# A change to a kernel

A Trainium2 kernel in Tile for eight cores. Each change is traced through the code before it is run; then its result is given, and at the end why.

## The reference

~~~python
import jax, jax.numpy as jnp
from jax import lax
import numpy as np
D_MODEL = 2048
BATCH = 1
SEQ = 256
DEPTH = 1
CHUNK = 64
POOL_WINDOWS = (2, 4, 8, 16)
POOL_WIDTH = D_MODEL // 2
POOL_GROUP = POOL_WIDTH // len(POOL_WINDOWS)
RET_HEADS = 8
RET_QK_DIM = 128
RET_V_DIM = 256
RET_QK_WIDTH = RET_HEADS * RET_QK_DIM
RET_V_WIDTH = RET_HEADS * RET_V_DIM
D_FF = 5632
CONV_WIDTH = 3
ROPE_BASE = 10000.0
RMS_EPS = 1e-6
GN_EPS = 1e-5
IN_SPLITS = (POOL_WIDTH, RET_QK_WIDTH, RET_QK_WIDTH, RET_V_WIDTH, RET_V_WIDTH, D_MODEL, D_MODEL)
IN_WIDTH = POOL_WIDTH + 2 * RET_QK_WIDTH + 2 * RET_V_WIDTH + 2 * D_MODEL
kernel_name = "hybrid_pool_retention_convglu_block"
def rmsnorm(x, g):
    xf = x.astype(jnp.float32)
    y = xf * lax.rsqrt(jnp.mean(xf * xf, axis=-1, keepdims=True) + RMS_EPS)
    return (y * g.astype(jnp.float32)).astype(x.dtype)
def pool_branch(p, w_group, scale):
    B, T, _ = p.shape
    pf = p.astype(jnp.float32)
    csum = jnp.pad(jnp.cumsum(pf, axis=1), ((0, 0), (1, 0), (0, 0)))
    t = jnp.arange(T)
    means = []
    for gi, w in enumerate(POOL_WINDOWS):
        cg = csum[:, :, gi * POOL_GROUP:(gi + 1) * POOL_GROUP]
        upper = cg[:, 1:]
        lower = jnp.take(cg, jnp.maximum(t + 1 - w, 0), axis=1)
        cnt = jnp.minimum(t + 1, w).astype(jnp.float32)
        means.append((upper - lower) / cnt[None, :, None])
    pooled = jnp.concatenate(means, axis=-1) - pf
    pooled = pooled.reshape(B, T, len(POOL_WINDOWS), POOL_GROUP)
    mixed = jnp.einsum('btgc,gcd->btgd', pooled, w_group.astype(jnp.float32))
    mixed = mixed.reshape(B, T, POOL_WIDTH) * scale.astype(jnp.float32)
    return mixed.astype(p.dtype)
def rotary(x):
    T, d = x.shape[1], x.shape[-1]
    half = d // 2
    inv = ROPE_BASE ** (-jnp.arange(half, dtype=jnp.float32) / half)
    ang = jnp.arange(T, dtype=jnp.float32)[:, None] * inv[None, :]
    cos = jnp.cos(ang)[None, :, None, :]
    sin = jnp.sin(ang)[None, :, None, :]
    x1, x2 = x[..., :half], x[..., half:]
    return jnp.concatenate([x1 * cos - x2 * sin, x2 * cos + x1 * sin], axis=-1)
def retention(q, k, v):
    B, T, H, dk = q.shape
    dv = v.shape[-1]
    N = T // CHUNK
    log_g = jnp.log(1.0 - 2.0 ** (-5.0 - jnp.arange(H, dtype=jnp.float32)))
    j = jnp.arange(CHUNK, dtype=jnp.float32)
    intra_decay = jnp.exp(jnp.abs(j[:, None] - j[None, :])[None] * log_g[:, None, None])
    q_decay = jnp.exp((j + 1.0)[:, None] * log_g[None, :])
    k_decay = jnp.exp((CHUNK - 1.0 - j)[:, None] * log_g[None, :])
    chunk_decay = jnp.exp(CHUNK * log_g)
    qc = q.reshape(B, N, CHUNK, H, dk)
    kc = k.reshape(B, N, CHUNK, H, dk)
    vc = v.reshape(B, N, CHUNK, H, dv)
    scores = jnp.einsum('bnihd,bnjhd->bnhij', qc, kc) * intra_decay[None, None]
    intra = jnp.einsum('bnhij,bnjhe->bnihe', scores, vc)
    def step(state, inp):
        qn, kn, vn = inp
        cross = jnp.einsum('bihd,bhde->bihe', qn * q_decay[None, :, :, None], state)
        state = state * chunk_decay[None, :, None, None] + jnp.einsum(
            'bjhd,bjhe->bhde', kn * k_decay[None, :, :, None], vn)
        return state, cross
    s0 = jnp.zeros((B, H, dk, dv), jnp.float32)
    _, cross = lax.scan(step, s0, (qc.swapaxes(0, 1), kc.swapaxes(0, 1), vc.swapaxes(0, 1)))
    out = intra + cross.swapaxes(0, 1)
    return out.reshape(B, T, H, dv)
def retention_branch(q, k, v, g, gn_gain):
    B, T, _ = q.shape
    qf = rotary(q.astype(jnp.float32).reshape(B, T, RET_HEADS, RET_QK_DIM))
    kf = rotary(k.astype(jnp.float32).reshape(B, T, RET_HEADS, RET_QK_DIM)) * (RET_QK_DIM ** -0.5)
    vf = v.astype(jnp.float32).reshape(B, T, RET_HEADS, RET_V_DIM)
    o = retention(qf, kf, vf)
    mu = jnp.mean(o, axis=-1, keepdims=True)
    var = jnp.mean(jnp.square(o - mu), axis=-1, keepdims=True)
    o = (o - mu) * lax.rsqrt(var + GN_EPS)
    o = o.reshape(B, T, RET_V_WIDTH) * gn_gain.astype(jnp.float32)
    return (jax.nn.silu(g.astype(jnp.float32)) * o).astype(q.dtype)
def conv_glu(h, w_up, conv_w, conv_b, w_down):
    ug = h @ w_up
    gate, up = ug[..., :D_FF], ug[..., D_FF:]
    gate = lax.conv_general_dilated(
        gate, conv_w[:, None, :].astype(gate.dtype), window_strides=(1,),
        padding=((CONV_WIDTH - 1, 0),), dimension_numbers=('NWC', 'WIO', 'NWC'),
        feature_group_count=D_FF) + conv_b
    return (jax.nn.silu(gate) * up) @ w_down
def setup_float32(seed: int = 0) -> dict:
    key = jax.random.key(0)
    ks = jax.random.split(key, 16)
    f32 = jnp.float32
    def w(k, shape, fan_in):
        return jax.random.normal(k, shape, f32) * (fan_in ** -0.5)
    def gain(k, shape):
        return 1.0 + 0.02 * jax.random.normal(k, shape, f32)
    return {
        "x": jax.random.normal(ks[0], (BATCH, SEQ, D_MODEL), f32),
        "norm_mix": gain(ks[1], (DEPTH, D_MODEL)),
        "w_in": w(ks[2], (DEPTH, D_MODEL, IN_WIDTH), D_MODEL),
        "w_pool_group": w(ks[3], (DEPTH, len(POOL_WINDOWS), POOL_GROUP, POOL_GROUP), POOL_GROUP),
        "pool_scale": gain(ks[4], (DEPTH, POOL_WIDTH)),
        "w_pool_proj": w(ks[5], (DEPTH, POOL_WIDTH, D_MODEL), POOL_WIDTH),
        "ret_gn_gain": gain(ks[6], (DEPTH, RET_V_WIDTH)),
        "w_ret_proj": w(ks[7], (DEPTH, RET_V_WIDTH, D_MODEL), RET_V_WIDTH),
        "w_out": w(ks[8], (DEPTH, D_MODEL, D_MODEL), D_MODEL),
        "norm_ffn": gain(ks[9], (DEPTH, D_MODEL)),
        "w_up": w(ks[10], (DEPTH, D_MODEL, 2 * D_FF), D_MODEL),
        "conv_w": w(ks[11], (DEPTH, CONV_WIDTH, D_FF), CONV_WIDTH),
        "conv_b": 0.02 * jax.random.normal(ks[12], (DEPTH, D_FF), f32),
        "w_down": w(ks[13], (DEPTH, D_FF, D_MODEL), D_FF),
        "norm_final": gain(ks[14], (D_MODEL,)),
    }
def reference_float32(x, norm_mix, w_in, w_pool_group, pool_scale, w_pool_proj, ret_gn_gain,
              w_ret_proj, w_out, norm_ffn, w_up, conv_w, conv_b, w_down, norm_final):
    split_idx = np.cumsum(IN_SPLITS)[:-1].tolist()
    h = x
    for l in range(DEPTH):
        u = rmsnorm(h, norm_mix[l])
        z = u @ w_in[l]
        p, q, k, v, g_ret, g_pool_br, g_ret_br = jnp.split(z, split_idx, axis=-1)
        y_pool = pool_branch(p, w_pool_group[l], pool_scale[l]) @ w_pool_proj[l]
        y_ret = retention_branch(q, k, v, g_ret, ret_gn_gain[l]) @ w_ret_proj[l]
        merged = jax.nn.sigmoid(g_pool_br) * y_pool + jax.nn.sigmoid(g_ret_br) * y_ret
        h = h + merged @ w_out[l]
        h = h + conv_glu(rmsnorm(h, norm_ffn[l]), w_up[l], conv_w[l], conv_b[l], w_down[l])
    return rmsnorm(h, norm_final)
_drawn_inputs = setup_float32
def setup_float32(seed=0):
    import zlib
    import numpy as np
    out = dict(_drawn_inputs(seed))
    spreads = {}
    factors = {'norm_mix': 3.345,
     'pool_scale': 22.078,
     'ret_gn_gain': 26.801,
     'norm_ffn': 13.707,
     'conv_b': 20.036,
     'norm_final': 7.745}
    for name, (base, spread) in spreads.items():
        noise = np.random.default_rng([zlib.crc32(name.encode()), seed]).standard_normal(out[name].shape)
        drawn = base * np.exp(spread * noise) if base else spread * noise
        out[name] = __import__('jax').numpy.asarray(drawn.astype(out[name].dtype))
    for name, factor in factors.items():
        out[name] = (out[name] * factor).astype(out[name].dtype)
    return out
def setup_inputs():
    return {k: jnp.asarray(v).astype(jnp.bfloat16) for k, v in setup_float32(0).items()}
def reference(**inputs):
    out = reference_float32(**{k: v.astype(jnp.float32) for k, v in inputs.items()})
    return jax.tree.map(lambda v: v.astype(jnp.bfloat16), out)
~~~

## The kernel

This version passes the check below. Parts that the changes do not touch are left out, as marked.

~~~python
import math
import numpy as np
import ml_dtypes
import concourse.bass as bass
import concourse.tile as tile
from concourse import mybir
from concourse.libnrt import PhysicalAddress, get_dma_mask_from_physical, logical_to_physical_core_id
F32 = mybir.dt.float32
I32 = mybir.dt.int32
BF16 = mybir.dt.bfloat16
ALU = mybir.AluOpType
ACTF = mybir.ActivationFunctionType
N_CORES = 8
GROUPS = [list(range(N_CORES))]
T = 256
D = 2048
KD = D // 128
HEADS = 8
CHUNK = 64
D_FF = 5632
FF = D_FF // N_CORES
NJ = FF // 128
FT = FF - 128 * NJ
POOL_WINDOWS = (2, 4, 8, 16)
WMAX = POOL_WINDOWS[-1]
EPS = 1e-6
GN_EPS = 1e-5
ALL = ("core_a", "core_b", "hbm")
COLS = ("hbm", "core_a", "core_b")
def input_shard_spec():
    return {
        "w_pool_group": (None, ("core_a", "core_b"), None, "hbm"),
        "pool_scale": (None, ALL),
        "w_pool_proj": (None, None, ALL),
        "ret_gn_gain": (None, ALL),
        "w_ret_proj": (None, None, ALL),
        "x": (None, None, "hbm"),
        "norm_mix": (None, "hbm"),
        "w_out": (None, None, COLS),
        "norm_ffn": (None, COLS),
        "conv_w": (None, None, ALL),
        "conv_b": (None, ALL),
        "w_down": (None, None, COLS),
    }
def _tables():
    bf = ml_dtypes.bfloat16
    half = 64
    inv = (10000.0 ** (-np.arange(half, dtype=np.float32) / half)).astype(np.float32)
    ang = np.arange(T, dtype=np.float32)[:, None] * inv[None, :]
    cs = np.stack([np.cos(ang), np.sin(ang)], axis=1).astype(np.float32)
    cs = cs.reshape(2, 128, 2, half).transpose(1, 0, 2, 3).copy()
    t = np.arange(T)
    same = (t[:, None] // CHUNK) == (t[None, :] // CHUNK)
    earlier = (t[:, None] // CHUNK) < (t[None, :] // CHUNK)
    dec = []
    for h in range(HEADS):
        lg = np.log(1.0 - 2.0 ** (-5.0 - h))
        m = np.where(same | earlier, np.exp(np.abs(t[:, None] - t[None, :]) * lg), 0.0)
        m = m * (128.0 ** -0.5)
        dec.append(m[0:128])
    dec = np.stack(dec).astype(bf)
    band = []
    for w in POOL_WINDOWS:
        s = t[:, None]
        tt = t[None, :]
        cnt = np.minimum(tt + 1, w)
        b = np.where((s <= tt) & (s > tt - w), 1.0 / cnt, 0.0) - (s == tt)
        band.append(np.concatenate([b[0:128, 0:128 + WMAX], b[128:256, 128:256]], axis=1))
    band = np.repeat(np.stack(band), 2, axis=0).astype(bf)
    return cs, dec, band
def kernel(tc: tile.TileContext, ins: dict, outs: list) -> None:
    nc = tc.nc
    PE, DVE, ACT, POOL, SP = nc.tensor, nc.vector, nc.scalar, nc.gpsimd, nc.sync
    cs_np, dec_np, band_np = _tables()
    cs_d = nc.inline_tensor(cs_np, name="rope_cs")
    dec_d = nc.inline_tensor(dec_np, name="decay")
    band_d = nc.inline_tensor(band_np, name="poolband")
    pid = nc.partition_id([mybir.EngineType.SP, mybir.EngineType.DVE])
    side = pid % 2
    out = outs[0]
    x = ins["x"]
    SYNC = mybir.DependencyInfo(mybir.DependencyClass.Sync, mybir.DependencyReason.DATA)
    with (
        tc.sbuf_pool(name="w", bufs=1) as wp,
        tc.sbuf_pool(name="sb", bufs=1) as sb,
        tc.sbuf_pool(name="tmp", bufs=2) as tmp,
        tc.psum_pool(name="mm", bufs=5) as pmm,
        tc.psum_pool(name="sm", bufs=3) as psm,
    ):
        def mmt(shape, dt=F32):
            return pmm.tile(shape, dt, name="mm", tag="mm")
        def smt(shape, dt=F32):
            return psm.tile(shape, dt, name="sm", tag="sm")
        def t1(shape, dt, name, tag=None):
            return sb.tile(shape, dt, name=name, tag=tag or name)
        def tt(shape, dt, name, tag=None):
            return tmp.tile(shape, dt, name=name, tag=tag or name)
        stream = []
        def load(out_, in_, after=(), q=None, win=2900):
            d = (q or SP).dma_start(out=out_, in_=in_)
            n_bytes, run = 2 if out_.dtype == BF16 else 4, 1
            run = n_bytes * out_.shape[-1]
            for e in out_.shape:
                n_bytes *= e
            ns = n_bytes / 330.0 * (max(1, 512 // run) if run < 512 else 1)
            ahead = 0
            for p, t in reversed(stream):
                ahead += t
                if ahead >= win:
                    tc.add_manual_dep(d.ins, p.ins.name, SYNC, reason="weight stream window")
                    break
            for o in after:
                tc.add_manual_dep(d.ins, o.ins.name, SYNC, reason="exchange goes first")
            stream.append((d, ns))
            return d
        identb = t1([128, 128], BF16, "identb")
        onesf = t1([128, 128], BF16, "onesf")
        onesb = t1([128, 1], BF16, "onesb")
        epsb = t1([128, 1], F32, "epsb")
        vmix = t1([8, 128], BF16, "vmix")
        vec = t1([32, 128], BF16, "vec")
        cs = t1([128, 2, 2, 64], F32, "cs")
        dec = t1([128, 256], BF16, "dec")
        band = t1([128, 256 + WMAX], BF16, "band")
        wg = t1([128, 2, 128], BF16, "wg")
        gfin = t1([128, 256], BF16, "gfin")
        xh = [t1([128, D // 2], BF16, f"xh{i}") for i in range(2)]
        xown = t1([128, 2, 256], BF16, "xown")
        wgp = wp.tile([128, 24, 256], BF16, name="wgp", tag="wgp")
        wgr, wpl = wgp[:, 0:KD], wgp[:, KD:24]
        wqkv = wp.tile([128, KD, 512], BF16, name="wqkv", tag="wqkv")
        wgate = wp.tile([128, KD, 512], BF16, name="wgate", tag="wgate")
        wpp = wp.tile([128, 8, 256], BF16, name="wpp")
        wrp = wp.tile([128, KD, 256], BF16, name="wrp")
        wo = wp.tile([128, KD, 256], BF16, name="wo")
        wu = wp.tile([128, KD, 2 * FF], BF16, name="wu")
        def w_in_v(a, n, col, width):
            row = side * 1024 + 128 * a if a < 8 else 1024 - side * 1024 + 128 * (a - 8)
            return ins["w_in"][0, bass.ds(row, 128 * n), bass.ds(col, width)].rearrange("(k p) n -> p k n", p=128)
        KG = 4
        def ksl(g, n=KG):
            return slice(n * g, n * g + n)
        load(xh[0][:], x[0, 0:128, :], win=9000)
        load(xh[1][:], x[0, 128:256, :], win=9000, q=ACT)
        ACT.dma_start(out=vmix[:], in_=ins["norm_mix"][0, :].rearrange("(k p) -> k p", p=128))
        POOL.memset(identb[:], 1.0)
        POOL.affine_select(out=identb[:], in_=identb[:], compare_op=ALU.is_equal, fill=0.0, base=0,
                           pattern=[[-1, 128]], channel_multiplier=1)
        def load_qkv(a, n, after=()):
            load(wqkv[:, a:a + n, 0:256], w_in_v(a, n, side * 1024 + (pid // 2) * 256 + 1024, 256), after=after)
            load(wqkv[:, a:a + n, 256:512], w_in_v(a, n, pid * 256 + 3072, 256), after=after)
        for a, n in ((0, 2), (2, 2), (4, 4)):
            load_qkv(a, n)
        wpp_v = ins["w_pool_proj"][0, :, :].rearrange("(k p) n -> p k n", p=128)
        wrp_v = ins["w_ret_proj"][0, :, :].rearrange("(k p) n -> p k n", p=128)
        wo_v = ins["w_out"][0, :, :].rearrange("(k p) n -> p k n", p=128)
        w_up_v = ins["w_up"][0, :, :].rearrange("(k p) n -> p k n", p=128)
        UPC = ((0, 256), (256, FF - 256))
        def load_gate(g, sides=(0, 1), after=()):
            for b in sides:
                load(wgate[:, ksl(g), 256 * b:256 * b + 256],
                     w_in_v(4 * g, 4, pid * 256 + (7168 + 2048 * b), 256), after=after)
        def load_up(h, g, sides=(0, 1), after=()):
            ks = ksl(g)
            for b in sides:
                c, n = UPC[h]
                load(wu[:, ks, FF * b + c:FF * b + c + n], w_up_v[:, ks, bass.ds(pid * FF + (D_FF * b + c), n)],
                     after=after)
        warm = t1([128, 256], BF16, "warm")
        DVE.memset(epsb[:], EPS)
        DVE.memset(onesb[:], 1.0)
        pre = t1([128, 1], F32, "pre")
        ACT.activation(pre[:], epsb[:], ACTF.Silu)
        POOL.memset(onesf[:], 1.0)
        def rsqrt(y, v):
            n = v.shape[1]
            yi = y.bitcast(I32)
            half = tt([128, n], F32, "nwh")
            t = tt([128, n], F32, "nwt")
            DVE.tensor_scalar(out=yi, in0=v.bitcast(I32), scalar1=1, scalar2=None, op0=ALU.logical_shift_right)
            DVE.tensor_scalar(out=half[:], in0=v, scalar1=-0.5, scalar2=None, op0=ALU.mult)
            DVE.tensor_scalar(out=yi, in0=yi, scalar1=-1, scalar2=0x5F3759DF, op0=ALU.mult, op1=ALU.add)
            for _ in range(2):
                for c in range(n):
                    DVE.scalar_tensor_tensor(out=t[:, c:c + 1], in0=y[:, c:c + 1], scalar=half[:, c:c + 1],
                                             in1=y[:, c:c + 1], op0=ALU.mult, op1=ALU.mult)
                for c in range(n):
                    DVE.scalar_tensor_tensor(out=y[:, c:c + 1], in0=t[:, c:c + 1], scalar=1.5,
                                             in1=y[:, c:c + 1], op0=ALU.add, op1=ALU.mult)
        def chip_core(arm, rank):
            there = arm.logical - arm.logical % N_CORES + rank
            pa = PhysicalAddress.from_phys(logical_to_physical_core_id(there, arm.node_id_4, trn_type="TRN2"))
            mask = get_dma_mask_from_physical(arm.pa.phys, pa.phys)
            return dict(pid=pa.pnc, routing_id=pa.rid, dma_engine_mask=mask), bin(mask).count("1")
        def pair_send(cc, sem, pieces):
            for arm in tc.SwitchCoreId([mybir.EngineType.Pool], n=128):
                to, inc = chip_core(arm, (arm.logical % N_CORES) ^ 1)
                for dst, src in pieces:
                    cc.remote_dma(dst(arm.logical % 2), src, remote_sem=sem, **to)
            return inc * len(pieces)
        gmix = t1([128, 8], F32, "gmix")
        uA = t1([128, 2, 8, 128], BF16, "uA")
# ... lines 203 to 209 left out
        def u(i, k):
            return uA[:, i, k, :] if k < 8 else uB[:, i, k - 8, :]
        def row_bcast(dst, rr):
            hi = tt([128, 128], BF16, "dhi")
            lo = tt([128, 128], BF16, "dlo")
            DVE.tensor_scalar(out=hi[:], in0=identb[:], scalar1=rr, scalar2=None, op0=ALU.mult)
            DVE.scalar_tensor_tensor(out=lo[:], in0=identb[:], scalar=rr, in1=hi[:], op0=ALU.mult, op1=ALU.subtract)
            pb = smt([128, 128])
            PE.matmul(pb[:], lhsT=onesf[:], rhs=hi[:], start=True, stop=False)
            PE.matmul(pb[:], lhsT=onesf[:], rhs=lo[:], start=False, stop=True)
            ACT.copy(dst, pb[:])
        mixall = t1([128, 8, T], BF16, "mixall")
        oall = t1([128, 2, KD, 128], BF16, "oall")
# ... lines 223 to 230 left out
        ) as cc:
            zA = [mmt([128, 512]) for _ in range(2)]
            zP = mmt([128, 2, 256])
            def za_mm(k0, k1, halves=(0, 1)):
                for k in range(k0, k1):
                    for i in halves:
                        PE.matmul(zA[i][:], lhsT=u(i, k), rhs=wqkv[:, k, :], start=(k == 0), stop=(k == KD - 1))
            with tc.manual_schedule(engines=ENG3):
                DVE.memset(warm[:], 0.0)
                pw = mmt([128, 256])
                for n in range(10):
                    PE.matmul(pw[:], lhsT=warm[:, 0:128], rhs=warm[:], start=True, stop=True)
                junk = t1([128, D // 2], BF16, "junk0", tag="mgall")
                ACT.activation(junk[:], xh[0][:], ACTF.Square, accum_out=ssx[:, 0:1])
                u_ops = []
                for i in range(2):
                    pd, pa = smt([128, 5, 128], BF16), mmt([128, 3, 128], BF16)
                    for k in (0, 1, 5, 6, 2, 3, 4, 7):
                        PE.transpose(pd[:, k, :] if k < 5 else pa[:, k - 5, :], xh[i][:, 128 * k:128 * k + 128],
                                     identb[:])
                    if i == 0:
                        pv = smt([128, 8], BF16)
                        PE.transpose(pv[:], vmix[:], identb[0:8, 0:8])
                        DVE.tensor_copy(gmix[:], pv[:])
                    for a, b in ((0, 2), (2, 5)):
                        DVE.tensor_tensor(
                            out=uA[:, i, a:b, :], in0=pd[:, a:b, :],
                            in1=gmix[:, a:b].unsqueeze(2).broadcast_to([128, b - a, 128]), op=ALU.mult)
                    for k in range(5, 8):
                        u_op = ACT.activation(uA[:, i, k, :], pa[:, k - 5, :], ACTF.Copy, scale=gmix[:, k:k + 1])
                    u_ops.append(u_op)
                    inc = pair_send(cc, cc.sems[i], [(lambda sd, i=i: uB[:, i], uA[:, i])])
                    cc.wait_inc(cc.sems[i], inc, acquire=[uB[:, i]])
                for g in range(2):
                    load(wpl[:, ksl(g), :], w_in_v(4 * g, 4, (pid // 2) * 256, 256), after=[u_ops[g]])
                for a, n in ((8, 2), (10, 2), (12, 2), (14, 2)):
                    load_qkv(a, n)
                load(cs[:], cs_d[:, :, :, :])
                load(band[:], band_d[bass.ds(pid, 1), :, :].rearrange("a p n -> p (a n)"))
                for g in range(4):
                    load(wgr[:, ksl(g), :], w_in_v(4 * g, 4, pid * 256 + 5120, 256), win=4500)
                    if g == 0:
                        load(dec[:], dec_d[bass.ds(pid, 1), :, :].rearrange("a p n -> p (a n)"))
                load(wg[:], ins["w_pool_group"][0, 0, :, :].rearrange("(p k) n -> p k n", k=2))
                load_gate(0)
                load_gate(1)
                junk = t1([128, D // 2], BF16, "junk1", tag="hall")
                DVE.scalar_tensor_tensor(out=junk[:], in0=xh[1][:], scalar=1.0, in1=xh[1][:], op0=ALU.mult,
                                         op1=ALU.mult, accum_out=ssx[:, 1:2])
                inc = pair_send(cc, cc.sems[2], [(lambda sd: ssxr[:], ssx[:])])
                cc.wait_inc(cc.sems[2], inc, acquire=[ssxr[:]])
                POOL.dma_start(out=vec[0:2, :], in_=ins["norm_ffn"][0, :].rearrange("(k p) -> k p", p=128))
                POOL.dma_start(out=vec[2:4, :], in_=ins["ret_gn_gain"][0, :].rearrange("(k p) -> k p", p=128))
                POOL.dma_start(out=vec[4:5, :], in_=ins["pool_scale"][:, :])
                POOL.dma_start(out=vec[5:20, :], in_=ins["conv_w"][0, :, 0:128 * NJ].rearrange("c (k p) -> c k p", p=128))
                POOL.dma_start(out=vec[20:25, :], in_=ins["conv_b"][0, 0:128 * NJ].rearrange("(k p) -> k p", p=128))
                POOL.dma_start(out=vec[25:28, 0:FT], in_=ins["conv_w"][0, :, 128 * NJ:FF])
                POOL.dma_start(out=vec[28:29, 0:FT], in_=ins["conv_b"][:, 128 * NJ:FF])
                for i in range(2):
                    DVE.tensor_copy(xown[:, i, :], xh[i][:, bass.ds((pid // 2) * 256, 256)])
                za_mm(0, 4, (0,))
                za_mm(0, 4, (1,))
                za_mm(4, 8)
                for k in range(8):
                    for i in range(2):
                        PE.matmul(zP[:, i, :], lhsT=u(i, k), rhs=wpl[:, k, :],
                                  start=(k == 0 and i == 0), stop=(k == 7 and i == 1))
                za_mm(8, 12)
                za_mm(12, KD, (0,))
                za_mm(12, KD, (1,))
                DVE.tensor_tensor(out=ssq[:], in0=ssx[:], in1=ssxr[:], op=ALU.add)
                DVE.tensor_scalar(out=ssq[:], in0=ssq[:], scalar1=1.0 / D, scalar2=EPS, op0=ALU.mult, op1=ALU.add)
                rsqrt(rx2[:], ssq[:])
            psb = []
            for i in range(2):
                pb = t1([128, 256], BF16, f"p{i}")
                ACT.activation(pb[:], zP[:, i, :], ACTF.Copy, scale=rx[i])
                psb.append(pb)
            with tc.manual_schedule(engines={mybir.EngineType.PE}):
                csr = t1([128, 2, 2, 64], F32, "csr")
                for i in range(2):
                    DVE.tensor_scalar(out=csr[:, i], in0=cs[:, i], scalar1=rx[i], scalar2=None, op0=ALU.mult)
                rots, vt, rot_ops = [], [], []
                for i in range(2):
                    q4 = zA[i][:, 0:256].rearrange("p (a h f) -> p a h f", a=2, h=2)
                    ta = tt([128, 2, 2, 64], F32, "rt1", tag="f1")
                    tb = tt([128, 2, 2, 64], F32, "rt2", tag="f2")
                    cosb = csr[:, i, 0, :].unsqueeze(1).broadcast_to([128, 4, 64])
                    sinb = csr[:, i, 1, :].unsqueeze(1).broadcast_to([128, 2, 64])
                    DVE.tensor_tensor(out=ta[:].rearrange("p a h f -> p (a h) f"),
                                      in0=zA[i][:, 0:256].rearrange("p (a f) -> p a f", a=4), in1=cosb, op=ALU.mult)
                    DVE.tensor_tensor(out=tb[:, :, 0, :], in0=q4[:, :, 1, :], in1=sinb, op=ALU.mult)
                    DVE.tensor_tensor(out=tb[:, :, 1, :], in0=q4[:, :, 0, :], in1=sinb, op=ALU.mult)
                    rot = tt([128, 2, 2, 64], BF16, "rot")
                    rot_ops.append(DVE.tensor_tensor(out=rot[:, :, 0, :], in0=ta[:, :, 0, :], in1=tb[:, :, 0, :], op=ALU.subtract))
                    DVE.tensor_tensor(out=rot[:, :, 1, :], in0=ta[:, :, 1, :], in1=tb[:, :, 1, :], op=ALU.add)
                    rots.append(rot)
                    v = t1([128, 256], BF16, f"v{i}")
                    ACT.activation(v[:], zA[i][:, 256:512], ACTF.Copy, scale=rx[i])
                    vt.append(v)
                snd = t1([128, T], BF16, "snd")
                def rot_t(i):
                    pq = smt([128, 2, 128], BF16)
                    for a in range(2):
                        PE.transpose(pq[:, a, :], rots[i][:, a].rearrange("p h f -> p (h f)"), identb[:])
                    ts_ = slice(128 * i, 128 * i + 128)
                    op = DVE.tensor_copy(snd[:, ts_].unsqueeze(1), pq[:, bass.ds(1 - side, 1), :])
                    DVE.tensor_copy(qkT[:, bass.ds(side, 1), ts_], pq[:, bass.ds(side, 1), :])
                    return op
                zG = mmt([128, 2, 256])
                def zg_mm(k0, k1):
                    for k in range(k0, k1):
                        for i in range(2):
                            PE.matmul(zG[:, i, :], lhsT=u(i, k), rhs=wgr[:, k, :],
                                      start=(k == 0 and i == 0), stop=(k == KD - 1 and i == 1))
                rbx = t1([128, T], F32, "rbx")
                zg_mm(0, 4)
                pp = smt([128, 2, T])
                for c in range(2):
                    p0, p1 = [pb[:].rearrange("p (q k) -> p k q", k=2)[:, c, :] for pb in psb]
                    PE.matmul(pp[:, c, 0:128], lhsT=p0, rhs=band[:, 0:128], start=(c == 0), stop=False)
                    PE.matmul(pp[:, c, 128:256], lhsT=p1, rhs=band[:, 128 + WMAX:], start=False, stop=False)
                    PE.matmul(pp[:, c, 128:128 + WMAX], lhsT=p0, rhs=band[:, 128:128 + WMAX],
                              start=False, stop=(c == 1))
                ACT.copy(pooled[:], pp[:])
                rot_t(0)
                zg_mm(4, 7)
                rot_t(1)
                zg_mm(7, 10)
                vecT = t1([128, 32], F32, "vecT")
                pv2 = smt([128, 32], BF16)
                PE.transpose(pv2[:, 0:29], vec[0:29, :], identb[0:29, 0:29])
                DVE.tensor_copy(vecT[:, 0:25], pv2[:, 0:25])
                DVE.tensor_copy(vecT[0:FT, 25:29], pv2[0:FT, 25:29])
# ... lines 365 to 371 left out
                for g in range(2):
                    load(wpp[:, ksl(g), :], wpp_v[:, ksl(g), :])
                load(wrp[:, ksl(0), :], wrp_v[:, ksl(0), :])
                inc = pair_send(cc, cc.sems[3], [(lambda sd: qkT[:, sd, :], snd[:]), (lambda sd: poolr[:], pooled[:])])
                cc.wait_inc(cc.sems[3], inc, acquire=[qkT[:], poolr[:]])
# ... lines 377 to 379 left out
        ) as cc, tc.manual_schedule(engines={mybir.EngineType.PE}):
            s_x, s_o, s_m, s_h, s_s = cc.sems[0], cc.sems[1:3], cc.sems[3:5], cc.sems[5:7], cc.sems[7]
            zg_mm(10, 15)
            ps = smt([128, 384])
            PE.matmul(ps[:, 0:256], lhsT=qkT[:, 1, 0:128], rhs=qkT[:, 0, :], start=True, stop=True)
            PE.matmul(ps[:, 256:384], lhsT=qkT[:, 1, 128:256], rhs=qkT[:, 0, 128:256], start=True, stop=True)
            pT = t1([128, 384], BF16, "pT")
            DVE.tensor_tensor(out=pT[:, 0:256], in0=ps[:, 0:256], in1=dec[:], op=ALU.mult)
            DVE.tensor_tensor(out=pT[:, 256:384], in0=ps[:, 256:384], in1=dec[:, 0:128], op=ALU.mult)
            zg_mm(15, KD)
            sgg = []
            for i in range(2):
                gg = t1([128, 256], BF16, f"gg{i}")
                ACT.activation(gg[:], zG[:, i, :], ACTF.Silu, scale=rx[i])
                sgg.append(gg)
            tgate = t1([128, 4, T], BF16, "tgate")
            pgt = [mmt([128, 4, 128]) for _ in range(2)]
            def gate_mm(k0, k1, halves=(0, 1)):
                for k in range(k0, k1):
                    for ct in range(4):
                        for i in halves:
                            PE.matmul(pgt[i][:, ct, :], lhsT=wgate[:, k, 128 * ct:128 * ct + 128],
                                      rhs=u(i, k), start=(k == 0 and ct == 0),
                                      stop=(k == KD - 1 and ct == 3))
            def gate_out(i):
                ts_ = slice(128 * i, 128 * i + 128)
                gs = tt([128, 4, 128], F32, "gs", tag="f5")
                DVE.tensor_tensor(out=gs[:], in0=pgt[i][:],
                                  in1=rbx[:, ts_].unsqueeze(1).broadcast_to([128, 4, 128]), op=ALU.mult)
                ACT.activation(tgate[:, :, ts_], gs[:], ACTF.Tanh, scale=0.5)
            gate_mm(0, 1)
            po = smt([128, 2, 256])
            PE.matmul(po[:, 0, :], lhsT=pT[:, 0:128], rhs=vt[0][:], start=True, stop=True)
            PE.matmul(po[:, 1, :], lhsT=pT[:, 128:256], rhs=vt[0][:], start=True, stop=False)
            PE.matmul(po[:, 1, :], lhsT=pT[:, 256:384], rhs=vt[1][:], start=False, stop=True)
            pm = smt([128, T])
            for n, (c, half) in enumerate([(c, half) for half in (pooled, poolr) for c in range(2)]):
                PE.matmul(pm[:], lhsT=wg[:, c, :], rhs=half[:, c, :], start=(n == 0), stop=(n == 3))
            mix = t1([128, T], BF16, "mix")
            ACT.activation(mix[:], pm[:], ACTF.Copy, scale=pscale)
            o_inc = cc.remote_dma_broadcast_einops(
                mixall[:], mix[:], remote_sem=s_x, repeat="R p f -> S p R f")
            mv = t1([128, 2, 2], F32, "bnmv")
            for i in range(2):
                st = tt([128, 6], F32, "bnst")
                DVE.bn_stats(out=st[:], in_=po[:, i, :])
                DVE.bn_aggr(out=mv[:, i, :], in_=st[:])
# ... lines 427 to 429 left out
            for i in range(2):
                on = tt([128, 256], BF16, "on", tag="b1")
                ACT.activation(on[:], po[:, i, :], ACTF.Identity, bias=nmu[:, i:i + 1])
                ons.append(on)
            gv = t1([128, 2], F32, "gnv")
            rs = t1([128, 2], F32, "gnr")
            DVE.tensor_scalar(out=gv[:], in0=mv[:, :, 1], scalar1=GN_EPS, scalar2=None, op0=ALU.add)
            rsqrt(rs[:], gv[:])
            gate_mm(1, 6)
            ogT_ops, og_ops = [], []
            for i in range(2):
                og = tt([128, 256], BF16, "og", tag="b2")
                og_op = DVE.scalar_tensor_tensor(out=og[:], in0=ons[i][:], scalar=rs[:, i:i + 1], in1=sgg[i][:],
                                         op0=ALU.mult, op1=ALU.mult)
                og_ops.append(og_op)
                if i == 1:
                    gate_mm(6, 7)
                pg = smt([128, 2, 128], BF16)
                for e in range(2):
                    PE.transpose(pg[:, e, :], og[:, 128 * e:128 * e + 128], identb[:])
                ogT = t1([128, 2, 128], BF16, f"ogT{i}")
                ogT_ops.append(DVE.tensor_tensor(
                    out=ogT[:], in0=pg[:], in1=ggn.unsqueeze(2).broadcast_to([128, 2, 128]), op=ALU.mult))
                inc = cc.remote_dma_broadcast_einops(
                    oall[:, i].rearrange("p (r e) f -> p r e f", e=2), ogT[:],
                    remote_sem=s_o[i], repeat="R p e f -> S p R e f")
                if i == 0:
                    cc.wait_inc(s_x, o_inc, acquire=[mixall[:]])
                    cc.wait_inc(s_o[0], inc, acquire=[oall[:, 0]])
                else:
                    cc.wait_inc(s_o[1], inc, acquire=[oall[:, 1]])
            load(wrp[:, ksl(1), :], wrp_v[:, ksl(1), :])
            load(wrp[:, ksl(2), :], wrp_v[:, ksl(2), :], after=[og_ops[0]])
            load(wrp[:, ksl(3), :], wrp_v[:, ksl(3), :], after=[og_ops[0]], win=4500)
            for g in range(4):
                load(wo[:, ksl(g), :], wo_v[:, ksl(g), :])
            gate_mm(7, 11)
            gate_mm(11, KD, (0,))
            gate_out(0)
            mg_ops = []
            for i in range(2):
                ts_ = slice(128 * i, 128 * i + 128)
                pyp = mmt([128, 2, 128])
                for c in range(2):
                    for k in range(8):
                        PE.matmul(pyp[:, c, :], lhsT=wpp[:, k, 128 * c:128 * c + 128], rhs=mixall[:, k, ts_],
                                  start=(k == 0), stop=(k == 7))
                m1 = tt([128, 2, 128], F32, "m1", tag="f1")
                DVE.scalar_tensor_tensor(out=m1[:], in0=tgate[:, 0:2, ts_], scalar=1.0, in1=pyp[:],
                                         op0=ALU.add, op1=ALU.mult)
                inc = 0
                for c in range(2):
                    pyr = mmt([128, 128])
                    for k in range(KD):
                        PE.matmul(pyr[:], lhsT=wrp[:, k, 128 * c:128 * c + 128], rhs=oall[:, i, k, :],
                                  start=(k == 0), stop=(k == KD - 1))
                    m2 = tt([128, 128], F32, "m2", tag="f2")
                    DVE.scalar_tensor_tensor(out=m2[:], in0=tgate[:, 2 + c, ts_], scalar=1.0, in1=pyr[:],
                                             op0=ALU.add, op1=ALU.mult)
                    mg = t1([128, 128], BF16, f"mg{i}{c}")
                    mg_ops.append(DVE.tensor_tensor(out=mg[:], in0=m1[:, c, :], in1=m2[:], op=ALU.add))
                    inc += cc.remote_dma_broadcast_einops(
                        mgall[:, i].rearrange("p (r e) f -> p r e f", e=2)[:, :, c, :], mg[:],
                        remote_sem=s_m[i], repeat="R p f -> S p R f")
                cc.wait_inc(s_m[i], inc, acquire=[mgall[:, i]])
                if i == 0:
# ... lines 496 to 507 left out
            def out_mm(ph, i, c):
                PE.matmul(ph[:], lhsT=xown[:, i, 128 * c:128 * c + 128], rhs=id2[:], start=True, stop=False)
                for n, k in enumerate(list(range(0, KD, 2)) + list(range(1, KD, 2))):
                    PE.matmul(ph[:], lhsT=wo[:, k, 128 * c:128 * c + 128],
                              rhs=mgall[:, i, k, :], start=False, stop=(n == KD - 1))
# ... lines 513 to 525 left out
            def out_ssq(i):
                pss = smt([128, 1])
                for c in range(2):
                    PE.matmul(pss[:], lhsT=sqts[2 * i + c][:], rhs=onesb[:], start=(c == 0), stop=(c == 1))
                ssh = t1([128, 1], F32, f"ssh{i}")
                DVE.tensor_copy(ssh[:], pss[:])
                return cc.remote_dma_broadcast_einops(
                    ssqall[:, i, :].unsqueeze(2), ssh[:], remote_sem=s_s, repeat="R p f -> S p R f")
            def out_tok(i):
                pth = smt([128, 2, 128], BF16)
                for c in range(2):
                    PE.transpose(pth[:, c, :], hbs[2 * i + c][:], identb[:])
                ACT.activation(htok[i][:], pth[:].rearrange("p c f -> p (c f)"), ACTF.Copy, scale=rms[:, i:i + 1])
# ... lines 539 to 558 left out
            def hs(k):
                b = k // 2
                return 2 * (b % 4 * 2 + b // 4) + k % 2
            def up_mm(pu, j, s, k, t0, tn):
                c0 = FF * s + 128 * j
                PE.matmul(pu[:, s, t0:t0 + tn], lhsT=wu[:, k, c0:c0 + 128], rhs=(hall[:, t0 // 128, hs(k), :] if tn == 128 else hall[:, :, hs(k), :]),
                          start=(k == 0 and s == 0 and t0 == 0), stop=(k == KD - 1 and s == 1 and t0 + tn == T))
            pu0, pu1 = mmt([128, 2, T]), mmt([128, 2, T])
            def up01(k0, k1, t0, tn):
                for k in range(k0, k1):
                    for j, pu in ((0, pu0), (1, pu1)):
                        for s in range(2):
                            up_mm(pu, j, s, k, t0, tn)
# ... lines 572 to 575 left out
        wdA = wp.tile([128, 4, 8, 256], BF16, name="wdA", tag="wqkv")
        wdB = wp.tile([128, 12, 256], BF16, name="wdB", tag="wgp")
# ... lines 578 to 583 left out
        def load_tail(after=(), q=None):
            a = next(tail)
            f0 = 128 * NJ + 16 * a
            load(wdB[:, 8 + a, :], wd_t[:, f0:f0 + 16, :], after=after, q=q)
# ... lines 588 to 593 left out
        actA = wp.tile([128, 4, 8, T], BF16, name="actA", tag="wgate")
# ... lines 595 to 599 left out
        ) as cc, tc.manual_schedule(engines=ENG3):
# ... lines 601 to 626 left out
                def src(self, s, a, b):
                    if self.last:
                        return self.ps[FT * s:FT * s + FT, a:b]
                    if isinstance(self.ps, list):
                        return self.ps[a // 128][:, s, :]
                    return self.ps[:, s, a:b]
# ... lines 633 to 645 left out
                def conv(self, a, b):
                    n = self.np
                    DVE.scalar_tensor_tensor(out=self.c1[0:n, a:b], in0=self.gsb[0:n, a + 1:b + 1],
                                             scalar=self.cw[1], in1=self.c0[0:n, a:b], op0=ALU.mult, op1=ALU.add)
                    DVE.scalar_tensor_tensor(out=self.c2[0:n, a:b], in0=self.gsb[0:n, a:b], scalar=self.cw[0],
                                             in1=self.c1[0:n, a:b], op0=ALU.mult, op1=ALU.add)
                    ACT.activation(self.sil[0:n, a:b], self.c2[0:n, a:b], ACTF.Silu)
                def send(self, a, b):
                    n, j = self.np, self.j
                    self.act_op = DVE.tensor_tensor(out=self.act[:, a:b], in0=self.sil[0:n, a:b],
                                                    in1=self.src(1, a, b), op=ALU.mult)
                    if self.last:
                        return cc.remote_dma_broadcast_einops(
                            actB[:, 8:12, :], self.act[:], remote_sem=s_a[3],
                            repeat="R (a q) f -> S (R q) a f", sizes={"a": 4, "q": 16})
                    dst = actA[:, j] if j < 4 else actB[:, 0:8, a:b]
                    sem = j // 2 if j < 4 else (2 if a == 0 else 4)
                    return cc.remote_dma_broadcast_einops(
                        dst, self.act[:, a:b], remote_sem=s_a[sem], repeat="R p f -> S p R f")
            def tail_mm(pl, k):
                rw = wu[:, k, :].rearrange("p (s f) -> p s f", s=2)[:, :, 128 * NJ:FF]
                for i in range(2):
                    PE.matmul(pl[:, i], lhsT=hall[:, i, hs(k), :], rhs=rw,
                              start=(k == 0 and i == 0), stop=(k == KD - 1 and i == 1))
# ... lines 670 to 745 left out
            def down_mm(pd, i, c0, cn, t0, t1):
                if t0 == 0:
                    PE.matmul(pd[:], lhsT=identb[:], rhs=htok[i][:, c0:c0 + cn], start=True, stop=False)
                for n in range(t0, t1):
                    av, wv = terms[n]
                    PE.matmul(pd[:], lhsT=av[:, 128 * i:128 * i + 128], rhs=wv[:, c0:c0 + cn],
                              start=False, stop=(n == len(terms) - 1))
            def down_sq(i, c):
                n = cuts[i][c][1]
                junk2 = tt([128, n], BF16, "junk2", tag="b2")
                ACT.activation(junk2[:], pd[i][c][:], ACTF.Square, scale=rh[:, i:i + 1], accum_out=sf[i][:, c:c + 1])
            def down_y(i, c):
                c0, n = cuts[i][c]
                DVE.scalar_tensor_tensor(out=yg[i][:, c0:c0 + n], in0=pd[i][c][:], scalar=rh[:, i:i + 1],
                                         in1=gfin[:, c0:c0 + n], op0=ALU.mult, op1=ALU.mult)
            def send_y(i, c0, cn, total=False):
                cols = slice(c0, c0 + cn)
                for arm in tc.SwitchCoreId([mybir.EngineType.Pool], n=128):
                    rank = arm.logical % N_CORES
                    to, sent = chip_core(arm, 0)
                    n = 16 // sent
                    for a in range(0, 128, 128 // n):
                        p = slice(a, a + 128 // n)
                        cc.remote_dma(gath[p, i, rank, cols], yg[i][p, cols], remote_sem=s_g[i], local_sem=s_l, **to)
                    cc.wait_inc(s_l, 16, acquire_for_writing=[yg[i][:, cols]], block_collective=(i == 1 and total))
                    if rank == 0 and total:
                        cc.wait_inc(s_g[i], 2 * 16 * N_CORES, acquire=[gath[:, i]])
            def send_s(i):
                inc = cc.remote_dma_broadcast_einops(
                    sfall[:, i], sf[i][:], remote_sem=s_f[i], repeat="R p f -> S p R f", local_sem=s_l)
                cc.wait_inc(s_l, POOL.remote_dma_broadcast_local_sem_inc, acquire_for_writing=[sf[i][:]])
                return inc
            def mean_sq(i, f_inc):
                cc.wait_inc(s_f[i], f_inc, acquire=[sfall[:, i]])
                return total_sq(i)
            def total_sq(i):
                sv = tt([128, 1], F32, "sv")
                DVE.tensor_reduce(out=sv[:], in_=sfall[:, i].rearrange("p r c -> p (r c)"),
                                  axis=mybir.AxisListType.X, op=ALU.add)
                DVE.reciprocal(sv[:], sv[:])
                return sv
            def root(sv):
                rf = tt([128, 1], F32, "rf")
                ACT.activation(rf[:], sv[:], ACTF.Sqrt, scale=float(D))
                return rf
            def norm(eng, i, rf, sd, ga, gb, q):
                gf = gath[:, i].rearrange("p (g s) f -> p s g f", s=2)[:, sd, ga:gb]
                c0, c1 = 1024 * sd + 256 * ga, 1024 * sd + 256 * gb
                dst = fin[:, i, c0:c1].rearrange("p (g f) -> p g f", f=256)
                if eng is ACT:
                    ACT.activation(dst, gf, ACTF.Copy, scale=rf[:])
                else:
                    eng.tensor_scalar(out=dst, in0=gf, scalar1=rf[:], scalar2=None, op0=ALU.mult)
                if q is not None:
                    store(i, c0, c1, q)
            def store(i, c0, c1, q):
                q.dma_start(out=out[0, 128 * i:128 * i + 128, c0:c1], in_=fin[:, i, c0:c1])
            NT = len(terms)
            cuts = [((0, 128), (128, 128)), ((0, 128), (128, 64), (192, 64))]
            pd = [[mmt([128, n]) for _, n in cuts[0]], [mmt([128, 128]), mmt([128, 64]), smt([128, 64])]]
            def downs(i, t0, t1, chunks):
                for c in chunks:
                    down_mm(pd[i][c], i, *cuts[i][c], t0, t1)
# ... lines 809 to 839 left out
            send_y(1, 128, 128, total=True)
            cc.wait_inc(s_f[1], f1, acquire=[sfall[:, 1]])
        with tc.If(pid_end == 0), tc.manual_schedule(engines=ENG3 | {mybir.EngineType.SP}):
            norm(ACT, 0, rf0, 1, 2, 3, SP)
# ... lines 844 to 855 left out
~~~

## The check

Each version is built for the chip and then run in the instruction-level simulator with its race detector on. The run must end, and the outputs must be finite and agree with the reference within bounds. A version can fail by a data race, a semaphore race, a deadlock, NaN or inf, wrong values, a read of memory that it has not written, or a refusal by the build. The simulator fills memory that was never written with NaN and refuses most reads of bytes that still belong to an earlier tile. Tile gives a tile its slot at its first write; tiles of one tag take their slots in the order in which the code first writes them, while other ready work may be reordered; a deadlock over slots is found when the kernel is built. The race detector takes semaphore waits and drains, with what follows from them, as order. Queue order serves between TensorE's matmuls and transposes, except in the row-tile case below; on another engine it does not order a compute instruction's write after an earlier compute instruction's read, whatever the distance. It also counts as data races, when nothing orders them, two engines on one PSUM bank and 32-partition quadrant, reads included; two matmuls from different row tiles of one tiling mode into one bank and quadrant; and two Pool instructions in which different Q7 cores both read or both write the same 16 partitions, the cores being counted from each operand's start partition. A wait on an engine's compute instruction covers its earlier compute instructions. Most reads of SBUF or PSUM bytes last written under another tensor's name are refused, padding included.

## Change 1, to the kernel above

~~~diff
--- before.py
+++ after.py
@@ -46,35 +46,22 @@
     bf = ml_dtypes.bfloat16
     half = 64
     inv = (10000.0 ** (-np.arange(half, dtype=np.float32) / half)).astype(np.float32)
-    ang = np.arange(T, dtype=np.float32)[:, None] * inv[None, :]
+    ang = np.arange(128, dtype=np.float32)[:, None] * inv[None, :]
     cs = np.stack([np.cos(ang), np.sin(ang)], axis=1).astype(np.float32)
-    cs = cs.reshape(2, 128, 2, half).transpose(1, 0, 2, 3).copy()
-    t = np.arange(T)
-    same = (t[:, None] // CHUNK) == (t[None, :] // CHUNK)
-    earlier = (t[:, None] // CHUNK) < (t[None, :] // CHUNK)
-    dec = []
-    for h in range(HEADS):
-        lg = np.log(1.0 - 2.0 ** (-5.0 - h))
-        m = np.where(same | earlier, np.exp(np.abs(t[:, None] - t[None, :]) * lg), 0.0)
-        m = m * (128.0 ** -0.5)
-        dec.append(m[0:128])
-    dec = np.stack(dec).astype(bf)
-    band = []
-    for w in POOL_WINDOWS:
-        s = t[:, None]
-        tt = t[None, :]
-        cnt = np.minimum(tt + 1, w)
-        b = np.where((s <= tt) & (s > tt - w), 1.0 / cnt, 0.0) - (s == tt)
-        band.append(np.concatenate([b[0:128, 0:128 + WMAX], b[128:256, 128:256]], axis=1))
-    band = np.repeat(np.stack(band), 2, axis=0).astype(bf)
-    return cs, dec, band
+    turn = np.concatenate([np.cos(128.0 * inv.astype(np.float64)), np.sin(128.0 * inv.astype(np.float64))])
+    parts = []
+    for _ in range(3):
+        parts.append(turn.astype(np.float32).astype(bf))
+        turn = turn - parts[-1].astype(np.float64)
+    core = np.array([[POOL_WINDOWS[c // 2], 1.0 / POOL_WINDOWS[c // 2], 2.0 ** (-5 - c)] for c in range(N_CORES)])
+    return cs, np.stack(parts), np.tile(core.reshape(1, -1), (128, 1)).astype(bf)
 def kernel(tc: tile.TileContext, ins: dict, outs: list) -> None:
     nc = tc.nc
     PE, DVE, ACT, POOL, SP = nc.tensor, nc.vector, nc.scalar, nc.gpsimd, nc.sync
-    cs_np, dec_np, band_np = _tables()
+    cs_np, turn_np, core_np = _tables()
     cs_d = nc.inline_tensor(cs_np, name="rope_cs")
-    dec_d = nc.inline_tensor(dec_np, name="decay")
-    band_d = nc.inline_tensor(band_np, name="poolband")
+    turn_d = nc.inline_tensor(turn_np, name="rope_turn")
+    core_d = nc.inline_tensor(core_np, name="core_consts")
     pid = nc.partition_id([mybir.EngineType.SP, mybir.EngineType.DVE])
     side = pid % 2
     out = outs[0]
@@ -113,7 +100,10 @@
                 tc.add_manual_dep(d.ins, o.ins.name, SYNC, reason="exchange goes first")
             stream.append((d, ns))
             return d
-        identb = t1([128, 128], BF16, "identb")
+        idw = t1([128, 128 + WMAX], BF16, "identb")
+        identb = idw[:, 0:128]
+        turn = t1([3, 128], BF16, "turn")
+        consts = t1([128, 3 * N_CORES], BF16, "consts")
         onesf = t1([128, 128], BF16, "onesf")
         onesb = t1([128, 1], BF16, "onesb")
         epsb = t1([128, 1], F32, "epsb")
@@ -143,9 +133,9 @@
         load(xh[0][:], x[0, 0:128, :], win=9000)
         load(xh[1][:], x[0, 128:256, :], win=9000, q=ACT)
         ACT.dma_start(out=vmix[:], in_=ins["norm_mix"][0, :].rearrange("(k p) -> k p", p=128))
-        POOL.memset(identb[:], 1.0)
-        POOL.affine_select(out=identb[:], in_=identb[:], compare_op=ALU.is_equal, fill=0.0, base=0,
-                           pattern=[[-1, 128]], channel_multiplier=1)
+        POOL.memset(idw[:], 1.0)
+        POOL.affine_select(out=idw[:], in_=idw[:], compare_op=ALU.is_equal, fill=0.0, base=0,
+                           pattern=[[-1, 128 + WMAX]], channel_multiplier=1)
         def load_qkv(a, n, after=()):
             load(wqkv[:, a:a + n, 0:256], w_in_v(a, n, side * 1024 + (pid // 2) * 256 + 1024, 256), after=after)
             load(wqkv[:, a:a + n, 256:512], w_in_v(a, n, pid * 256 + 3072, 256), after=after)
@@ -264,13 +254,11 @@
                 for g in range(2):
                     load(wpl[:, ksl(g), :], w_in_v(4 * g, 4, (pid // 2) * 256, 256), after=[u_ops[g]])
                 for a, n in ((8, 2), (10, 2), (12, 2), (14, 2)):
+                    if a == 12:
+                        load(cs[:, 0], cs_d[:, :, :])
                     load_qkv(a, n)
-                load(cs[:], cs_d[:, :, :, :])
-                load(band[:], band_d[bass.ds(pid, 1), :, :].rearrange("a p n -> p (a n)"))
                 for g in range(4):
                     load(wgr[:, ksl(g), :], w_in_v(4 * g, 4, pid * 256 + 5120, 256), win=4500)
-                    if g == 0:
-                        load(dec[:], dec_d[bass.ds(pid, 1), :, :].rearrange("a p n -> p (a n)"))
                 load(wg[:], ins["w_pool_group"][0, 0, :, :].rearrange("(p k) n -> p k n", k=2))
                 load_gate(0)
                 load_gate(1)
@@ -279,6 +267,8 @@
                                          op1=ALU.mult, accum_out=ssx[:, 1:2])
                 inc = pair_send(cc, cc.sems[2], [(lambda sd: ssxr[:], ssx[:])])
                 cc.wait_inc(cc.sems[2], inc, acquire=[ssxr[:]])
+                POOL.dma_start(out=consts[:], in_=core_d[:, :])
+                POOL.dma_start(out=turn[:], in_=turn_d[:, :])
                 POOL.dma_start(out=vec[0:2, :], in_=ins["norm_ffn"][0, :].rearrange("(k p) -> k p", p=128))
                 POOL.dma_start(out=vec[2:4, :], in_=ins["ret_gn_gain"][0, :].rearrange("(k p) -> k p", p=128))
                 POOL.dma_start(out=vec[4:5, :], in_=ins["pool_scale"][:, :])
@@ -288,9 +278,44 @@
                 POOL.dma_start(out=vec[28:29, 0:FT], in_=ins["conv_b"][:, 128 * NJ:FF])
                 for i in range(2):
                     DVE.tensor_copy(xown[:, i, :], xh[i][:, bass.ds((pid // 2) * 256, 256)])
+                dist = t1([128, T], F32, "dist")
+                POOL.iota(dist[:], pattern=[[1, T]], base=0, channel_multiplier=-1,
+                          allow_small_or_imprecise_dtypes=True)
+                count = t1([128, WMAX], F32, "count")
+                POOL.iota(count[:], pattern=[[1, WMAX]], base=1, channel_multiplier=0,
+                          allow_small_or_imprecise_dtypes=True)
+                mine = t1([128, 3], F32, "mine")
+                DVE.tensor_copy(mine[:], consts[:, bass.ds(pid * 3, 3)])
+                gamma = t1([128, 1], F32, "gamma")
+                DVE.tensor_scalar(out=gamma[:], in0=mine[:, 2:3], scalar1=-1.0, scalar2=1.0, op0=ALU.mult, op1=ALU.add)
+                gap = tt([128, T], F32, "gap", tag="f1")
+                DVE.scalar_tensor_tensor(out=gap[:], in0=dist[:], scalar=-1.0, in1=dist[:], op0=ALU.mult, op1=ALU.max)
+                powers = tt([128, T], F32, "powers", tag="f2")
+                POOL.tensor_tensor(out=powers[:], in0=gamma[:, 0:1].broadcast_to([128, T]), in1=gap[:], op=ALU.pow)
+                W = 128 + WMAX
+                past = tt([128, W], F32, "past", tag="f3")
+                DVE.tensor_scalar(out=past[:], in0=dist[:, 0:W], scalar1=0.0, scalar2=mine[:, 1:2], op0=ALU.is_ge,
+                                  op1=ALU.mult)
+                DVE.scalar_tensor_tensor(out=past[:], in0=dist[:, 0:W], scalar=mine[:, 0:1], in1=past[:], op0=ALU.is_lt,
+                                         op1=ALU.mult)
+                DVE.tensor_tensor(out=band[:, 0:W], in0=past[:], in1=idw[:], op=ALU.subtract)
+                DVE.tensor_copy(band[:, W:], band[:, 0:128])
+                DVE.reciprocal(count[:], count[:])
+                DVE.tensor_scalar(out=count[:], in0=count[:], scalar1=mine[:, 0:1], scalar2=1.0, op0=ALU.mult, op1=ALU.max)
+                DVE.tensor_tensor(out=count[:], in0=count[:], in1=past[:, 0:WMAX], op=ALU.mult)
+                DVE.tensor_tensor(out=band[:, 0:WMAX], in0=count[:], in1=idw[:, 0:WMAX], op=ALU.subtract)
+                DVE.tensor_scalar(out=dec[:], in0=powers[:], scalar1=128.0 ** -0.5, scalar2=None, op0=ALU.mult)
+                DVE.memset(dec[64:128, 0:64], 0.0)
                 za_mm(0, 4, (0,))
                 za_mm(0, 4, (1,))
                 za_mm(4, 8)
+                pt = smt([128, 2, 64])
+                PE.matmul(pt[:].rearrange("p a f -> p (a f)"), lhsT=onesf[0:3, :], rhs=turn[:], start=True, stop=True)
+                tc_, ts_ = [tt([128, 2, 64], F32, n, tag=g) for n, g in (("turnc", "f4"), ("turns", "f5"))]
+                DVE.tensor_tensor(out=tc_[:], in0=cs[:, 0], in1=pt[:, 0:1, :].broadcast_to([128, 2, 64]), op=ALU.mult)
+                DVE.tensor_tensor(out=ts_[:], in0=cs[:, 0], in1=pt[:, 1:2, :].broadcast_to([128, 2, 64]), op=ALU.mult)
+                DVE.tensor_tensor(out=cs[:, 1, 0, :], in0=tc_[:, 0, :], in1=ts_[:, 1, :], op=ALU.subtract)
+                DVE.tensor_tensor(out=cs[:, 1, 1, :], in0=tc_[:, 1, :], in1=ts_[:, 0, :], op=ALU.add)
                 for k in range(8):
                     for i in range(2):
                         PE.matmul(zP[:, i, :], lhsT=u(i, k), rhs=wpl[:, k, :],
~~~

### Trace

1. The hunks in order.
 - `_tables`: returns `cs` [128,2,64] fp32, `turn` [3,128] bf16 and `core` [128,24] bf16. The decay and band tables are gone.
 - Inline tensors: `turn_d` and `core_d` replace `dec_d` and `band_d`.
 - Tiles: `idw` [128,144] bf16 with `identb = idw[:, 0:128]`; `turn`; `consts`.
 - Pool memset and `affine_select` now cover 144 columns.
 - Loads: `cs[:, 0]` alone moves in front of `load_qkv(12, 2)`; the `band` and `dec` loads are removed.
 - Two Pool DMAs fill `consts` and `turn`.
 - Pool iotas and `pow`, with DVE arithmetic, build `band` and `dec`. Tmp tags f1, f2, f3 are used.
 - One matmul into a new `sm` tile `pt` and four DVE ops build `cs[:, 1]`. Tags f4, f5 are used.

2. Identity. The select tests `p - j == 0` for j = 0..143. Columns 0..127 give the identity, and columns 128..143 can never equal p ≤ 127, so they are 0. `identb` becomes an access pattern instead of a tile. Visible uses are `identb[:]`, `identb[0:8, 0:8]` and `identb[0:29, 0:29]`; `wgr = wgp[:, 0:KD]` is sliced again in the same way by `wgr[:, k, :]`. The definition of `id2` is left out.

3. Per-core constants. Row layout is `[w, 1/w, 2^(-5-c)]` for c = 0..7, flattened to 24 columns. For pid 0 columns 0..2 are 2, 0.5, 2^-5; for pid 3, columns 9..11 are 4, 0.25, 2^-8; for pid 7, columns 21..23 are 16, 1/16, 2^-12. All are exact in bf16. `POOL_WINDOWS[c // 2]` matches the old `np.repeat(..., 2)`. `pid` is fetched for SP and DVE, and the dynamic slice sits on a DVE copy, so the register exists there. The last slice ends at column 24, in bounds.

4. Decay. `dist` is `j - p`, that is t − s. `gap` is max(−dist, dist) = |t − s|. `gamma` is 1 − 2^(-5-c), exact in fp32. `powers` is gamma^gap, and `dec` is that times 128^-0.5 in bf16. Old values: rows 0..127, nonzero where chunk(s) ≤ chunk(t). Row 10, column 3: same chunk, gamma^7, kept. Row 70, column 10: chunk 1 against 0, old value 0; `DVE.memset(dec[64:128, 0:64], 0.0)` covers it. Row 70, column 200: earlier chunk, gamma^130, kept. No other zero block exists, since columns 128..255 lie in chunks 2 and 3. The memset follows the full write in code order on DVE, and Tile tracks that overlap.

5. Is `ALU.pow` legal on Pool? Both operands and the output are SBUF fp32, so the PSUM ban does not apply. `gamma` is broadcast with step 0 along the free dimension; all start at partition 0. The Trainium skill does not say which ALU ops Pool accepts. This is a residual risk. Values stay finite: the base is at least 31/32, the exponents run 0..255, and the smallest result is about 3e-4.

6. Band. After the first op `past` is (dist ≥ 0)/w; after the second it is multiplied by (dist < w). For w = 4, s = 20: columns 20..23 hold 0.25, column 24 has dist 4 and gives 0. This matches `(s <= tt) & (s > tt - w)`. Subtracting `idw` puts −0.75 on the diagonal. Columns 128..143 carry the overlap from rows 113..127 into the second half, as before.

7. Second block: old `b[128:256, 128:256]` has cnt = w throughout, because t ≥ 128. Does the copy read columns already corrected for the start? `DVE.tensor_copy(band[:, W:], band[:, 0:128])` precedes the write of `band[:, 0:WMAX]`, and 272 − 144 = 128 columns fit. Correct, with ranges 0..127 and 144..271 disjoint.

8. First columns. `count` holds t+1 = 1..16, then 1/(t+1), then max(w/(t+1), 1), then times `past`. For w = 4: t = 0 gives 4·0.25 = 1; t = 2 gives 4/3·0.25 = 1/3; t = 9 gives 0.25. That is 1/min(t+1, w). For w = 16, t = 15: 1/16. The reciprocal's input is never 0.

9. Rotary. `cs_np` is [angle row, cos/sin, 64], matching the shape of `cs[:, 0]`. `turn` splits cos and sin of 128·inv into three bf16 parts, about 24 bits. Ones [3,128] transposed times [3,128] sums the parts onto every partition of `pt` in fp32. `tc_` is cs·cosB and `ts_` is cs·sinB. `cs[:, 1, 0]` = cosA cosB − sinA sinB; `cs[:, 1, 1]` = sinA cosB + cosA sinB. Both are right for row t = 128 + p. The `csr` ops read `cs[:, i]` afterwards, with both halves written under the name `cs`.

10. `pt` in PSUM: 2·64·4 = 512 B, in one bank. `sm` first writes go `pd` (i=0), `pv`, `pd` (i=1), `pt`. `pt` takes a slot that these tiles have freed: their readers, the DVE copy to `gmix` and the DVE multiplies to `uA`, are all earlier in both queues. Could the K=3 matmul clash with earlier transposes in that bank? The transposes are separated from it by those DVE reads, which the slot release waits for. Each DVE multiply has one PSUM input only. A pair of PSUM inputs would be read wrongly; here in0 is `cs`, in SBUF.

11. Tmp slots, 2 per tag. f1: `gap`, `rt1`, `rt1`; the third needs `gap` released, after `powers`. f2: `powers`, `rt2`, `rt2`; the third needs `dec` written. Both releases come earlier in DVE order than the `rt` writes. f4, f5 free once `cs[:, 1]` is written; f3 frees after `count`. Other f3, f4 users are left out. No new tile is held across a later wait on its own tag.

12. Does the new DVE–Pool handshake close a cycle? Pool's `powers` needs `gamma` and `gap`; `gamma` needs the `consts` DMA and `gap` needs `dist`. Ahead of `gamma` on DVE stand `uA`, the `ssx` square and `xown`, needing only `xh` and transposes, nothing from the peer. The peer's sends 0..2 come before the new Pool work in code order and read nothing that it writes, and `ssxr` is read only later, by `ssq`. PE's `pt` needs `turn` from a Pool DMA and `onesf` from a Pool memset; neither waits on PE's later matmuls. The chain is acyclic.

13. Race checks. The Pool iotas, `pow` and select all start at partition 0 over 128 partitions, so each core keeps its own 16. The skill's GPSIMD page warns that consecutive Pool instructions are not a barrier when a different core wrote the data; here each core reads its own partitions. `gamma`, `gap`, `powers` and `dist` cross engines through tracked tiles, so Tile emits waits. All new two-input DVE ops start in one quadrant, so the hang clause does not apply.

14. Names and loads. `ts_` is now a kernel-level tuple element; `rot_t` and `gate_out` bind their own, and the later printed loop reassigns it first. `tt` in `kernel` is still the function. Removing the `dec` and `band` loads removes no waits other than their consumers' tracked ones; the consumers now wait on DVE. The stream window only counts the listed loads. SBUF growth is about 1.5 KiB plus any growth of f3 and f4; the total cannot be formed.

15. Weighing. Tables, masks and angle sums agree by value, and every new byte has a writer before its reader. The riskiest new access is Pool's `powers` between two DVE ops, closed by the tracked `gamma`, `gap` and `powers` tiles; the remaining doubt is acceptance of `pow` there and in unseen `identb` uses. The forecast is a pass.

Verdict before the run: it passes the check (chance of passing: 84 in 100).

### Result

The version passed the check.

## Why change 1 passed

A near version gave wrong values:

~~~text
AssertionError: relative error 1.307196e+00 > 2e-2
assert 1.3071958912758959 < 0.02
~~~

From that version to this one (the hunks that bear on the fault; 4 others are left out):

~~~diff
--- before.py
+++ after.py
@@ -265,12 +255,9 @@
                     load(wpl[:, ksl(g), :], w_in_v(4 * g, 4, (pid // 2) * 256, 256), after=[u_ops[g]])
                 for a, n in ((8, 2), (10, 2), (12, 2), (14, 2)):
+                    if a == 12:
+                        load(cs[:, 0], cs_d[:, :, :])
                     load_qkv(a, n)
-                load(cs[:, 0], cs_d[:, 0, :, :])
-                DVE.memset(cs[:, 1], 0.5)
-                DVE.memset(band[:], 0.1)
                 for g in range(4):
                     load(wgr[:, ksl(g), :], w_in_v(4 * g, 4, pid * 256 + 5120, 256), win=4500)
-                    if g == 0:
-                        DVE.memset(dec[:], 0.1)
                 load(wg[:], ins["w_pool_group"][0, 0, :, :].rearrange("(p k) n -> p k n", k=2))
                 load_gate(0)
@@ -290,7 +279,42 @@
                 for i in range(2):
                     DVE.tensor_copy(xown[:, i, :], xh[i][:, bass.ds((pid // 2) * 256, 256)])
+                dist = t1([128, T], F32, "dist")
+                POOL.iota(dist[:], pattern=[[1, T]], base=0, channel_multiplier=-1,
+                          allow_small_or_imprecise_dtypes=True)
+                count = t1([128, WMAX], F32, "count")
+                POOL.iota(count[:], pattern=[[1, WMAX]], base=1, channel_multiplier=0,
+                          allow_small_or_imprecise_dtypes=True)
+                mine = t1([128, 3], F32, "mine")
+                DVE.tensor_copy(mine[:], consts[:, bass.ds(pid * 3, 3)])
+                gamma = t1([128, 1], F32, "gamma")
+                DVE.tensor_scalar(out=gamma[:], in0=mine[:, 2:3], scalar1=-1.0, scalar2=1.0, op0=ALU.mult, op1=ALU.add)
+                gap = tt([128, T], F32, "gap", tag="f1")
+                DVE.scalar_tensor_tensor(out=gap[:], in0=dist[:], scalar=-1.0, in1=dist[:], op0=ALU.mult, op1=ALU.max)
+                powers = tt([128, T], F32, "powers", tag="f2")
+                POOL.tensor_tensor(out=powers[:], in0=gamma[:, 0:1].broadcast_to([128, T]), in1=gap[:], op=ALU.pow)
+                W = 128 + WMAX
+                past = tt([128, W], F32, "past", tag="f3")
+                DVE.tensor_scalar(out=past[:], in0=dist[:, 0:W], scalar1=0.0, scalar2=mine[:, 1:2], op0=ALU.is_ge,
+                                  op1=ALU.mult)
+                DVE.scalar_tensor_tensor(out=past[:], in0=dist[:, 0:W], scalar=mine[:, 0:1], in1=past[:], op0=ALU.is_lt,
+                                         op1=ALU.mult)
+                DVE.tensor_tensor(out=band[:, 0:W], in0=past[:], in1=idw[:], op=ALU.subtract)
+                DVE.tensor_copy(band[:, W:], band[:, 0:128])
+                DVE.reciprocal(count[:], count[:])
+                DVE.tensor_scalar(out=count[:], in0=count[:], scalar1=mine[:, 0:1], scalar2=1.0, op0=ALU.mult, op1=ALU.max)
+                DVE.tensor_tensor(out=count[:], in0=count[:], in1=past[:, 0:WMAX], op=ALU.mult)
+                DVE.tensor_tensor(out=band[:, 0:WMAX], in0=count[:], in1=idw[:, 0:WMAX], op=ALU.subtract)
+                DVE.tensor_scalar(out=dec[:], in0=powers[:], scalar1=128.0 ** -0.5, scalar2=None, op0=ALU.mult)
+                DVE.memset(dec[64:128, 0:64], 0.0)
                 za_mm(0, 4, (0,))
                 za_mm(0, 4, (1,))
                 za_mm(4, 8)
+                pt = smt([128, 2, 64])
+                PE.matmul(pt[:].rearrange("p a f -> p (a f)"), lhsT=onesf[0:3, :], rhs=turn[:], start=True, stop=True)
+                tc_, ts_ = [tt([128, 2, 64], F32, n, tag=g) for n, g in (("turnc", "f4"), ("turns", "f5"))]
+                DVE.tensor_tensor(out=tc_[:], in0=cs[:, 0], in1=pt[:, 0:1, :].broadcast_to([128, 2, 64]), op=ALU.mult)
+                DVE.tensor_tensor(out=ts_[:], in0=cs[:, 0], in1=pt[:, 1:2, :].broadcast_to([128, 2, 64]), op=ALU.mult)
+                DVE.tensor_tensor(out=cs[:, 1, 0, :], in0=tc_[:, 0, :], in1=ts_[:, 1, :], op=ALU.subtract)
+                DVE.tensor_tensor(out=cs[:, 1, 1, :], in0=tc_[:, 1, :], in1=ts_[:, 0, :], op=ALU.add)
                 for k in range(8):
                     for i in range(2):
~~~

The change holds because `band`, `dec` and the second half of `cs`, which used to be loaded, are rebuilt to the same values, up to rounding.

The easiest place to break is the order inside `band`. `DVE.tensor_copy(band[:, W:], band[:, 0:128])` must take the uncorrected columns, because the second block divides by w throughout. Only afterwards does `DVE.tensor_tensor(out=band[:, 0:WMAX], in0=count[:], in1=idw[:, 0:WMAX], op=ALU.subtract)` put in the shorter counts of the first tokens.

Beside it, `DVE.memset(dec[64:128, 0:64], 0.0)` restores the one zero block of the old mask, and the four operations after `pt` form the cosine and sine of the sum of two angles.

The near version is a stub at these places: `DVE.memset(cs[:, 1], 0.5)`, `DVE.memset(band[:], 0.1)` and `DVE.memset(dec[:], 0.1)`. All its bytes are written and finite, so only the comparison fails: `relative error 1.307196e+00 > 2e-2`. The message does not divide that error among the three constants. The rule comes from the reference code: pooling means, decay and rotation must have these values.

Access is ordered because `gamma`, `gap`, `powers` and `pt` are tiles whose dependencies Tile tracks. The simulator pass says nothing about how accurate `ALU.pow` is on a chip; not run.

The trace in hindsight. The forecast was right, for the right reasons: steps 4 and 6 to 9 compared the new values with the old tables.

Step 11 is false in "Both releases come earlier in DVE order": the last reader of `gap` is Pool's `powers` operation. DVE reaches that point through the `dec` write, which reads `powers`.

Step 12 is false in "needing only xh and transposes": the `uA` multiplies also read `gmix`, which comes from the `vmix` load. The copy to `mine`, waiting for `consts`, also stands ahead of `gamma`. The chain remains acyclic.

Step 14 is false in "removes no waits other than their consumers' tracked ones": `load` also ties a load to an earlier one of the stream. By its counts the first load of `load_gate(0)` waited for the `dec` load (397 + 3 x 794 + 199 = 2,978, the first sum to reach 2900); it now waits for the first `wgr` load. No value depends on that wait.

The result settles the doubt of step 5 for this build and simulator: `ALU.pow` on Pool was accepted. It also settles the unseen `identb` uses of step 2, the unseen f3 and f4 users of step 11 and the unformed space total of step 14.

To carry over. When loaded tables are replaced by on-chip arithmetic, recompute sample entries at the edges (first tokens, masked block, second half) and check that a copy of uncorrected columns comes before the correction.
